# Re-homing one layer-0 query block in the phasor buffer, with the layer-1 phasor scratch moved into the memory key and value buffers and the early ring retuned

A Trainium2 kernel in raw Bass, reviewed for correctness before it was run.

## The reference

~~~python
import math
import jax, jax.numpy as jnp
from jax import lax
import numpy as np
D_MODEL = 1024
BATCH = 1
SEQ = 256
DEPTH = 2
N_MEM = 256
D_MIX = D_MODEL
D_CONV = D_MIX // 4
D_ATTN = D_MIX // 2
D_SSM = D_MIX // 4
ATTN_HEAD_DIM = 64
ATTN_HEADS = D_ATTN // ATTN_HEAD_DIM
SB_BLOCK = 128
CONV_WIDTH = 31
SSM_GROUP = 16
SSM_GROUPS = D_SSM // SSM_GROUP
SSM_STATE = 64
MEM_HEADS = 4
MEM_HEAD_DIM = D_MODEL // MEM_HEADS
PEER_HEADS = 8
PEER_KEYS = 128
PEER_EXPERTS = PEER_KEYS * PEER_KEYS
PEER_QDIM = 256
PEER_HALF = PEER_QDIM // 2
PEER_TOPK = 16
PEER_CHUNK = 128
D_IN = 2 * D_CONV + 3 * D_ATTN + D_SSM
EPS = 1e-6
kernel_name = 'hybrid_conv_sba_s5_peer_block'
def rmsnorm(x, g):
    x32 = x.astype(jnp.float32)
    y = x32 * lax.rsqrt(jnp.mean(x32 * x32, axis=-1, keepdims=True) + EPS)
    return (y * g.astype(jnp.float32)).astype(x.dtype)
def conformer_conv(u, conv_w, conv_b, ln_g, ln_b):
    val, gate = jnp.split(u, 2, axis=-1)
    y = val * jax.nn.sigmoid(gate)
    y = lax.conv_general_dilated(
        y, conv_w[:, None, :].astype(y.dtype), window_strides=(1,),
        padding=[(CONV_WIDTH - 1, 0)], dimension_numbers=('NWC', 'WIO', 'NWC'),
        feature_group_count=D_CONV) + conv_b
    y32 = y.astype(jnp.float32)
    mu = jnp.mean(y32, axis=-1, keepdims=True)
    var = jnp.mean(jnp.square(y32 - mu), axis=-1, keepdims=True)
    y32 = (y32 - mu) * lax.rsqrt(var + EPS) * ln_g.astype(jnp.float32) + ln_b.astype(jnp.float32)
    return jax.nn.silu(y32).astype(u.dtype)
def stick_breaking_attention(q, k, v):
    b, h, s, dh = q.shape
    n_blk = s // SB_BLOCK
    k32 = k.astype(jnp.float32)
    scale = 1.0 / math.sqrt(dh)
    key_pos = jnp.arange(s)
    def one_block(i):
        start = i * SB_BLOCK
        q_blk = lax.dynamic_slice_in_dim(q, start, SB_BLOCK, axis=2).astype(jnp.float32)
        z = jnp.einsum('bhqd,bhkd->bhqk', q_blk, k32) * scale
        q_pos = start + jnp.arange(SB_BLOCK)
        mask = key_pos[None, :] < q_pos[:, None]
        log_stay = jnp.where(mask, jax.nn.log_sigmoid(-z), 0.0)
        later = lax.cumsum(log_stay, axis=3, reverse=True) - log_stay
        a = jnp.where(mask, jnp.exp(jax.nn.log_sigmoid(z) + later), 0.0)
        return jnp.einsum('bhqk,bhkd->bhqd', a.astype(v.dtype), v)
    out = lax.map(one_block, jnp.arange(n_blk))
    return jnp.transpose(out, (1, 0, 3, 2, 4)).reshape(b, s, h * dh)
def _ssm_combine(c1, c2):
    a1, b1 = c1
    a2, b2 = c2
    return a1 * a2, a2 * b1 + b2
def s5_ssm(u, lam_re, lam_im, log_dt, b_re, b_im, c_re, c_im, d_skip, glu_w, glu_b):
    bsz, s, _ = u.shape
    f32 = jnp.float32
    u32 = u.astype(f32)
    lam = lax.complex(jnp.minimum(lam_re.astype(f32), -1e-4), lam_im.astype(f32))
    dt = jnp.exp(log_dt.astype(f32))[:, None]
    lam_bar = jnp.exp(lam * dt)
    b_mat = lax.complex(b_re.astype(f32), b_im.astype(f32))
    b_bar = ((lam_bar - 1.0) / lam)[..., None] * b_mat
    c_mat = lax.complex(c_re.astype(f32), c_im.astype(f32))
    ug = u32.reshape(bsz, s, SSM_GROUPS, SSM_GROUP).astype(jnp.complex64)
    bu = jnp.einsum('bsgh,gph->sbgp', ug, b_bar)
    a = jnp.broadcast_to(lam_bar[None, None], (s, 1, SSM_GROUPS, SSM_STATE))
    _, states = lax.associative_scan(_ssm_combine, (a, bu), axis=0)
    y = jnp.einsum('sbgp,ghp->bsgh', states, c_mat).real.reshape(bsz, s, D_SSM)
    y = y + d_skip.astype(f32) * u32
    y = jax.nn.gelu(y)
    y = y * jax.nn.sigmoid(y @ glu_w.astype(f32) + glu_b.astype(f32))
    return y.astype(u.dtype)
def memory_cross_attention(h, mem_h, w_q, w_kv, w_o):
    b, s, _ = h.shape
    m = mem_h.shape[1]
    q = (h @ w_q).reshape(b, s, MEM_HEADS, MEM_HEAD_DIM)
    k, v = jnp.split(mem_h @ w_kv, 2, axis=-1)
    k = k.reshape(b, m, MEM_HEADS, MEM_HEAD_DIM)
    v = v.reshape(b, m, MEM_HEADS, MEM_HEAD_DIM)
    scores = jnp.einsum('bshd,bmhd->bhsm', q.astype(jnp.float32), k.astype(jnp.float32))
    p = jax.nn.softmax(scores / math.sqrt(MEM_HEAD_DIM), axis=-1)
    o = jnp.einsum('bhsm,bmhd->bshd', p.astype(v.dtype), v).reshape(b, s, D_MODEL)
    return o @ w_o
def peer_ffn(h, w_q, sub_keys, u_tab, v_tab):
    b, s, d = h.shape
    tokens = h.reshape(-1, PEER_CHUNK, d)
    def one_chunk(xc):
        q = (xc @ w_q).reshape(PEER_CHUNK, PEER_HEADS, 2, PEER_HALF)
        sc = jnp.einsum('chid,hikd->chik', q.astype(jnp.float32), sub_keys.astype(jnp.float32))
        top_s, top_i = lax.top_k(sc, PEER_TOPK)
        cand = top_s[:, :, 0, :, None] + top_s[:, :, 1, None, :]
        cand = cand.reshape(PEER_CHUNK, PEER_HEADS, PEER_TOPK * PEER_TOPK)
        best_s, best_c = lax.top_k(cand, PEER_TOPK)
        i1 = jnp.take_along_axis(top_i[:, :, 0], best_c // PEER_TOPK, axis=-1)
        i2 = jnp.take_along_axis(top_i[:, :, 1], best_c % PEER_TOPK, axis=-1)
        expert = i1 * PEER_KEYS + i2
        gate = jax.nn.softmax(best_s, axis=-1)
        u_e = jnp.take(u_tab, expert, axis=0)
        v_e = jnp.take(v_tab, expert, axis=0)
        act = jax.nn.gelu(jnp.einsum('chkd,cd->chk', u_e, xc).astype(jnp.float32))
        return jnp.einsum('chk,chkd->cd', (gate * act).astype(v_e.dtype), v_e)
    return lax.map(one_chunk, tokens).reshape(b, s, d)
def setup_inputs(seed: int = 0) -> dict:
    key = jax.random.key(seed)
    ks = iter(jax.random.split(key, 48))
    f32 = jnp.float32
    def nrm(shape, scale):
        return jax.random.normal(next(ks), shape, f32) * scale
    def gain(shape):
        return 1.0 + nrm(shape, 0.02)
    L = DEPTH
    G, P, H = SSM_GROUPS, SSM_STATE, SSM_GROUP
    return {
        'x': nrm((BATCH, SEQ, D_MODEL), 1.0),
        'mem': nrm((BATCH, N_MEM, D_MODEL), 1.0),
        'norm_mix_g': gain((L, D_MODEL)),
        'w_in': nrm((L, D_MODEL, D_IN), D_MODEL ** -0.5),
        'conv_w': nrm((L, CONV_WIDTH, D_CONV), CONV_WIDTH ** -0.5),
        'conv_b': nrm((L, D_CONV), 0.02),
        'conv_ln_g': gain((L, D_CONV)),
        'conv_ln_b': nrm((L, D_CONV), 0.02),
        'ssm_lambda_re': -0.5 + nrm((L, G, P), 0.01),
        'ssm_lambda_im': math.pi * jnp.arange(P, dtype=f32) + nrm((L, G, P), 0.01),
        'ssm_log_dt': jax.random.uniform(next(ks), (L, G), f32, math.log(1e-3), math.log(1e-1)),
        'ssm_b_re': nrm((L, G, P, H), (2.0 * H) ** -0.5),
        'ssm_b_im': nrm((L, G, P, H), (2.0 * H) ** -0.5),
        'ssm_c_re': nrm((L, G, H, P), (2.0 * P) ** -0.5),
        'ssm_c_im': nrm((L, G, H, P), (2.0 * P) ** -0.5),
        'ssm_d': nrm((L, D_SSM), 1.0),
        'ssm_glu_w': nrm((L, D_SSM, D_SSM), D_SSM ** -0.5),
        'ssm_glu_b': nrm((L, D_SSM), 0.02),
        'grp_norm_g': gain((L, D_MIX)),
        'w_out': nrm((L, D_MIX, D_MODEL), D_MIX ** -0.5),
        'norm_mem_g': gain((L, D_MODEL)),
        'mem_norm_g': gain((L, D_MODEL)),
        'w_mq': nrm((L, D_MODEL, D_MODEL), D_MODEL ** -0.5),
        'w_mkv': nrm((L, D_MODEL, 2 * D_MODEL), D_MODEL ** -0.5),
        'w_mo': nrm((L, D_MODEL, D_MODEL), D_MODEL ** -0.5),
        'norm_ffn_g': gain((L, D_MODEL)),
        'peer_wq': nrm((L, D_MODEL, PEER_HEADS * PEER_QDIM), D_MODEL ** -0.5),
        'peer_sub_keys': nrm((L, PEER_HEADS, 2, PEER_KEYS, PEER_HALF), PEER_HALF ** -0.5),
        'peer_u': nrm((L, PEER_EXPERTS, D_MODEL), D_MODEL ** -0.5),
        'peer_v': nrm((L, PEER_EXPERTS, D_MODEL), 0.5),
        'final_norm_g': gain((D_MODEL,)),
    }
def reference(x, mem, norm_mix_g, w_in, conv_w, conv_b, conv_ln_g, conv_ln_b,
              ssm_lambda_re, ssm_lambda_im, ssm_log_dt, ssm_b_re, ssm_b_im,
              ssm_c_re, ssm_c_im, ssm_d, ssm_glu_w, ssm_glu_b, grp_norm_g, w_out,
              norm_mem_g, mem_norm_g, w_mq, w_mkv, w_mo, norm_ffn_g, peer_wq,
              peer_sub_keys, peer_u, peer_v, final_norm_g):
    b, s, _ = x.shape
    for l in range(DEPTH):
        h = rmsnorm(x, norm_mix_g[l])
        proj = h @ w_in[l]
        p_conv, p_attn, p_ssm = jnp.split(proj, [2 * D_CONV, 2 * D_CONV + 3 * D_ATTN], axis=-1)
        y_conv = conformer_conv(p_conv, conv_w[l], conv_b[l], conv_ln_g[l], conv_ln_b[l])
        q, k, v = jnp.split(p_attn, 3, axis=-1)
        q = q.reshape(b, s, ATTN_HEADS, ATTN_HEAD_DIM).transpose(0, 2, 1, 3)
        k = k.reshape(b, s, ATTN_HEADS, ATTN_HEAD_DIM).transpose(0, 2, 1, 3)
        v = v.reshape(b, s, ATTN_HEADS, ATTN_HEAD_DIM).transpose(0, 2, 1, 3)
        y_attn = stick_breaking_attention(q, k, v)
        y_ssm = s5_ssm(p_ssm, ssm_lambda_re[l], ssm_lambda_im[l], ssm_log_dt[l],
                       ssm_b_re[l], ssm_b_im[l], ssm_c_re[l], ssm_c_im[l], ssm_d[l],
                       ssm_glu_w[l], ssm_glu_b[l])
        g = grp_norm_g[l]
        y = jnp.concatenate([
            rmsnorm(y_conv, g[:D_CONV]),
            rmsnorm(y_attn, g[D_CONV:D_CONV + D_ATTN]),
            rmsnorm(y_ssm, g[D_CONV + D_ATTN:]),
        ], axis=-1)
        x = x + y @ w_out[l]
        x = x + memory_cross_attention(rmsnorm(x, norm_mem_g[l]), rmsnorm(mem, mem_norm_g[l]),
                                       w_mq[l], w_mkv[l], w_mo[l])
        x = x + peer_ffn(rmsnorm(x, norm_ffn_g[l]), peer_wq[l], peer_sub_keys[l],
                         peer_u[l], peer_v[l])
    return rmsnorm(x, final_norm_g)
_drawn_inputs = setup_inputs
def setup_inputs(seed=0):
    import zlib
    import numpy as np
    out = dict(_drawn_inputs(seed))
    spreads = {}
    factors = {'ssm_lambda_re': 7.879,
     'ssm_glu_b': 3.126,
     'norm_mem_g': 3.785,
     'mem_norm_g': 3.515,
     'final_norm_g': 2.763}
    for name, (base, spread) in spreads.items():
        noise = np.random.default_rng([zlib.crc32(name.encode()), seed]).standard_normal(out[name].shape)
        drawn = base * np.exp(spread * noise) if base else spread * noise
        out[name] = __import__('jax').numpy.asarray(drawn.astype(out[name].dtype))
    for name, factor in factors.items():
        out[name] = (out[name] * factor).astype(out[name].dtype)
    return out
~~~

## The kernel before

This version passed the check below.

Parts that the change does not touch are left out, as marked.

~~~python
import math
import concourse.bass as bass
from concourse import mybir
from contextlib import ExitStack
F32 = mybir.dt.float32
BF16 = mybir.dt.bfloat16
U32 = mybir.dt.uint32
I32 = mybir.dt.int32
ALU = mybir.AluOpType
ACT = mybir.ActivationFunctionType
AXX = mybir.AxisListType.X
P = 128
S = 256
NC = S // P
D = 1024
KT = D // P
L = 2
M = 256
EPS = 1e-6
CH = 256
CT = CH // P
TAPS = 31
HALO = TAPS - 1
AH, AD = 8, 64
G, GH, GP = 16, 16, 64
ST = G * GP // P
MH, MD = 4, 256
PH, NK, TOP = 8, 128, 16
EXPERTS = NK * NK
BIG = 1e30
GONE = -3e38
MAGIC = 1.5 * 2 ** 23
TURN = 6.2831845
PI2 = (6.28125, 0.0019350051879882812, 3.019916050561733e-07)
BW = 256
LIN = (["u", "val", "gate"] + ["q"] * 2 + ["k"] * 2 + ["v"] * 2 + ["mk"] * 4 + ["mv"] * 4
       + ["out"] * 4 + ["mq"] * 4 + ["mo"] * 4 + ["wq"] * 8)
NLIN = len(LIN)
NBLK = NLIN + 1
FIRST = {s: LIN.index(s) for s in LIN}
PRM, _at = {}, 0
for _n, _w in (("conv_w", CT * TAPS), ("conv_b", 2), ("ln_g", 2), ("ln_b", 2), ("ssm_d", 2), ("glu_b", 2),
               ("grp_g", KT), ("mix_g", KT), ("mem_g", KT), ("memn_g", KT), ("ffn_g", KT), ("lam_re", ST), ("lam_im", ST),
               ("log_dt", ST), ("b", 512), ("c", 512), ("glu_w", 512)):
    PRM[_n] = (_at, _at + _w)
    _at += _w
NPRM = _at
NVEC = PRM["b"][0]
RING = 3
EARLY = 33
WIDE = 10
AHEAD = 1
STAY = 2
POCKET = WIDE + STAY + 2
SLOTS = 9
DIAGS = 4
WARM = 3
TP = P + 1
PER = PH * TOP
NST = L * NC
NG = NST * PER
G0 = 100
BEGIN = [0] + [G0 + PER * i + 4 for i in range(NST - 1)]
LAST = G0 + NG + 8
NEVER = 10 ** 9
LATER = [0] + [5] * (NST - 1)
def att_tick(ci, g, step):
    return BEGIN[ci] + 31 + 4 * g + step if ci else (30, 31, 32, 32, 33, 34, 35, 36)[step] + 3 * g
KEYS_AT = [[15, 15] + [13 + i * 27 // 18 for i in range(2, 14)] + [32, 32, 34, 35, 37, 38] + [40 + i for i in range(8)]
           + [53 + i for i in range(4)],
           [113 + i * 3 // 4 for i in range(32)]]
MIX_AT = [6 + i if i < 6 else 12 + (i - 6) * 3 // 2 for i in range(18)]
MQ_AT = [59 + i * 3 // 2 for i in range(8)]
SSM_LATER = [6, 0, 0, 0]
HEADS = [[0, 1, 2, 3], [7, 0, 6, 1, 4, 2, 5, 3], [0, 1, 2, 3, 4], [7, 0, 1, 2, 6, 5, 3, 4]]
KEPT = [[4, 5], [3, 4]]
POCKETS = [[6], [6, 5]]
WQ_AT = [[89, 91, 93, 95], [94 + i * 5 // 2 for i in range(8)],
         [94 + 4 * i for i in range(5)], [94, 98] + [106 + 8 * i for i in range(6)]]
def late_heads(ci):
    if ci % NC == 0:
        return []
    return [(h, TOP * h - 25) for h in range(PH) if h not in HEADS[ci - 1]]
def turned_anew(ci, h):
    return h == late_heads(ci)[0][0] or (ci, h) == (1, PH - 1)
TAKER = ["vector" if (n < 16 or 104 <= n < 144) and n % 8 in (2, 4, 7)
         or n < NG - PER and 44 <= n % PER < 60 and n % 4 == 2 else "tensor" for n in range(NG)]
TAKEN = [TAKER[:n].count(TAKER[n]) for n in range(NG)]
FINAL = [G0 + PER * (NST - 1) + 14, G0 + PER * NST + 3]
SINGLE = NG - 4
HELD = {2: 8, 3: 7}
SLOT = [n % 7 for n in range(20)] + [(6, 8, 0, 1, 7, 2, 3, 4, 5)[n % 9] for n in range(NG - 20)]
USED = [SLOT[:n].count(SLOT[n]) for n in range(NG)]
def in_slot_before(n):
    return max(k for k in range(n) if SLOT[k] == SLOT[n])
def back(ap):
    (pstep, pn), (step, n) = ap.ap
    return bass.AP(ap.tensor, ap.offset + step * (n - 1), [[pstep, pn], [-step, n]])
# ... lines 99 to 104 left out
def build(nc, x_d, mem_d, blocks_d, prm_d, rows_d, experts0_d, experts1_d, out_d):
    ctx = ExitStack()
    with ctx:
        def sb(name, shape, dt=F32):
            return ctx.enter_context(nc.sbuf_tensor(name, shape, dt))
        def sem(name):
            return ctx.enter_context(nc.semaphore(name))
        x = sb("x", [P, NC, D])
        slots = sb("slots", [P, SLOTS, 2 * D])
        ring = sb("ring", [P, RING, KT * BW])
        kept = sb("kept", [P, STAY, KT * BW])
        prm = sb("prm", [P, NPRM])
        keys = sb("keys", [P, 2 * PH, NK])
        scores = sb("scores", [P, PH, 2 * NK])
        htok = sb("htok", [P, 2, D])
        T = sb("phasor", [P, ST, 2, TP])
        cneg = sb("cneg", [P, ST, 32])
        kv = sb("kv", [P, KT * BW])
        kT = kv[:, 0:4 * S].rearrange("p (t s) -> p t s", t=4)
        vt = kv[:, 4 * S:].rearrange("p (c n) -> p c n", c=NC)
        memK = sb("memK", [P, KT, M])
        memV = sb("memV", [P, 2, D])
        hT = sb("hT", [P, KT, P])
        W_ = sb("w", [P, 2 * ST * TP])
# ... lines 129 to 140 left out
        iota16 = sb("iota16", [P, TOP])
        times = sb("times", [P, TP])
        diag = sb("diag", [P, DIAGS, P])
        sp_ = sb("ssm_small", [P, 20, ST])
        powi = sb("powi", [P, ST], I32)
        wend = sb("wend", [P, ST, 2])
        ini = sb("ini", [P, ST, 2])
        ss = sb("ss", [P, 1])
        root = sb("root", [P, 1])
# ... lines 150 to 173 left out
        cand, cand2 = cands[:, 0:TOP * TOP], cands[:, TOP * TOP:]
        oneh = cands[:, :].rearrange("p (i a b) -> p i a b", i=2, a=TOP)
        cur2 = cand2.rearrange("p (i n) -> p i n", i=2)
        cand8 = cand[:, 0:64]
        firsth = diag[:, 0:2, :].rearrange("p i (a b) -> p i a b", a=8)
        best = sb("best", [P, 2, TOP])
        nbest = sb("nbest", [P, 2, 1])
        bestc = sb("bestc", [P, TOP], U32)
        bab = sb("bab", [P, 2, TOP], U32)
        i12 = sb("i12", [P, 2, TOP])
        idx = [sb(f"expert{j}", [P, TOP], U32) for j in range(2)]
        gexp = sb("gexp", [P, 2, TOP])
        gsum = sb("gsum", [P, 2, 1])
        ginv = sb("ginv", [P, 2, 1])
        dot = sb("dot", [P, 2, TOP])
        gel = sb("gel", [P, 2, TOP])
        coef = sb("coef", [P, 2, TOP])
        yT = hT
        W = W_[:, 0:2 * ST * P].rearrange("p (t r s) -> p t r s", t=ST, r=2)
        W2 = W.rearrange("p (a t) r s -> p a t r s", a=2)
        T2 = T[:, :, :, :].rearrange("p (a t) r s -> p a t r s", a=2)
        near = W_[:, 0:ST * TP].rearrange("p (t s) -> p t s", t=ST)
        phase = W_[:, ST * TP:2 * ST * TP].rearrange("p (t s) -> p t s", t=ST)
        cfg = [[home[:, i * 512:(i + 1) * 512].rearrange("p (t r n) -> p t r n", t=ST, r=2) for i in range(2)]
               for home in (htok[:, 0, :], W_)]
        sq = W_[:, 0:KT * P].rearrange("p (t s) -> p t s", t=KT)
        pr = pr_[:, :].rearrange("p (b i t r s) -> p b i t r s", b=2, i=2, t=2, r=2)
        moT = pr_[:, 0:1024].rearrange("p (t s) -> p t s", t=KT)
        mqT = pr_[:, 1024:2048].rearrange("p (t s) -> p t s", t=KT)
        ys, cacc, sgl, lnt = va, sg, uT, qT[:, 0:CT, :]
        flat = slots[:, :, :].rearrange("p s n -> p (s n)")
        memX = [flat[:, 0:2048].rearrange("p (m d) -> p m d", m=2),
                pr_[:, :].rearrange("p (m d) -> p m d", m=2)]
        memH = [flat[:, 2048:4096].rearrange("p (t s) -> p t s", t=KT),
                W_[:, 0:2048].rearrange("p (t s) -> p t s", t=KT)]
        outs = [W_[:, 0:1024], pr_[:, 0:1024]]
        spot = [(flat, 0)] + [(pr_, 0)] * (NST - 1)
        sns = [home[:, a:a + 512].rearrange("p (h n) -> p h n", h=2) for home, a in spot]
        sps = [home[:, a + 512:a + 1024].rearrange("p (h n) -> p h n", h=2) for home, a in spot]
        aTs = [home[:, a + 1024:a + 2048].rearrange("p (e h k s) -> p e h k s", e=2, h=2, k=2) for home, a in spot]
        remains = [htok[:, ci % 2, 0:2 * (S + 1)].rearrange("p (h n) -> p h n", h=2) for ci in range(NST)]
        mE = W_[:, 0:1024].rearrange("p (h m) -> p h m", h=MH)
        rowT = hT[:, :, :].rearrange("p t s -> p (t s)")
        mPT = rowT.rearrange("p (h m s) -> p h m s", h=MH, m=2)
        pqT = qT[:, :, :].rearrange("p (b t) s -> p b t s", b=2)
        squares, squares1, squaresM = rowT, htok[:, 1, :], W_[:, ST * TP:ST * TP + D]
        bank = [ctx.enter_context(nc.psum_tensor(f"bank{i}", [P, 512], F32)) for i in range(8)]
        def prm_of(name):
# ... lines 222 to 226 left out
        Bl = prm_of("b").rearrange("p (a r n) -> p a r n", a=2, r=2)
        Cl = prm_of("c").rearrange("p (t r n) -> p t r n", t=ST, r=2)
        gluw = prm_of("glu_w").rearrange("p (k n) -> p k n", k=CT)
        const_ok = sem("const_ok")
# ... lines 231 to 262 left out
        y_used = sem("y_used")
        cbar_ready = sem("cbar_ready")
        ssm_gelu = sem("ssm_gelu")
        ssm_gated = sem("ssm_gated")
# ... lines 267 to 292 left out
        first_part = sem("first_part")
        final_rs = sem("final_rs")
        out_left = sem("out_left")
        out_right = sem("out_right")
        stored = sem("stored")
        turn = {}
        order, spots, free_at = [], [], {}
        second = []
        stays = {}
        def place(ci, what):
            l, c = divmod(ci, NC)
            h = what - FIRST["wq"]
            if c == 0 and h in KEPT[l]:
                return WIDE + KEPT[l].index(h)
            if c == 0 and h in POCKETS[l]:
                return POCKET + POCKETS[l].index(h)
            if ci == 1 and what < 2:
                return WIDE + STAY + what
            if ci == 1 and what in HELD:
                return place_of_slot(HELD[what])
            r = sum(p < WIDE for p, _ in spots) - sum(l == 0 and c and n in HELD for (l, n), c in zip(order, second))
            if EARLY - 7 <= r < EARLY - 1:
                r += RING if r < EARLY - 4 else -RING
            return (r + AHEAD) % WIDE if r < EARLY else (r - EARLY) % RING
        def lain(j):
            p, n = spots[j]
            return spots.index((p, n - 1)) if n else None
        def slot_at(p):
            return 2 + (p - RING + 4) % (WIDE - RING)
        def place_of_slot(s):
            return next(p for p in range(RING, WIDE) if slot_at(p) == s)
        def home(p):
            if p < RING:
                return ring[:, p, :]
            if p < WIDE:
                return slots[:, slot_at(p), :]
            if p < WIDE + STAY:
                return kept[:, p - WIDE, :]
            if p < POCKET:
                return (W_, pr_)[p - WIDE - STAY][:, 0:KT * BW]
            if p == POCKET:
                return kv[:, :]
            return T[:, :, :, :].rearrange("p t r s -> p (t r s)")[:, 0:KT * BW]
        lateT = W_[:, 1024:2048].rearrange("p (t s) -> p t s", t=KT)
        def late_home(ci, h):
            return hT if (ci, h) == (1, PH - 1) else lateT
        block = ctx.enter_context(nc.Block())
        @block.tensor
        def _(eng):
# ... lines 342 to 352 left out
            def take(ci, what, whole=True):
                l, c = divmod(ci, NC)
                if c and (l, what) in stays:
                    j = stays[l, what]
                    return home(spots[j][0]), j
                p = place(ci, what)
                j = len(order)
                spots.append((p, sum(p == q for q, _ in spots)))
                order.append((l, what))
                second.append(c)
                if c == 0 and what >= FIRST["wq"] and (what - FIRST["wq"] in KEPT[l]
                                                       or what - FIRST["wq"] not in HEADS[ci]):
                    stays[l, what] = j
                if whole:
                    eng.wait_ge(loaded[p], 16 * (spots[j][1] + 1))
                return home(p), j
            def free_with(j, b):
                free_at[j] = (filled[b], contents[b])
# ... lines 371 to 441 left out
            def ssm(ci):
# ... lines 443 to 460 left out
                for pair in ((0, 1), (2,), (3,)) if ci else ((0, 1), (2, 3)):
                    j = pair[-1]
                    yield at + 27 + 2 * j
                    if pair[0] == 0:
                        fill(by, ("ssm y", ci))
                        eng.wait_ge(cbar_ready, 3 * (l + 1))
                    eng.wait_ge(turned, 2 * (4 * ci + j + 1))
                    for a in range(2):
# ... lines 469 to 602 left out
            def mem_part(ci):
# ... lines 604 to 606 left out
                eng.wait_ge(norm_diag, 2 * ci + 2)
                norm_turn(ci, "mem norm", squares)
                for n in range(4):
                    yield at + MQ_AT[2 * n]
                    b = 2 + n % 2
                    if n == 0:
                        read_out(("mem norm", 0, ci))
                    fill(b, ("mq", n, ci))
                    w, j = take(ci, FIRST["mq"] + n)
                    w = w.rearrange("p (k n) -> p k n", k=KT)
                    free_with(j, b)
                    half(b, w, hT, 0, ("mem norm", 1, ci) if n == 0 else None)
                    yield at + MQ_AT[2 * n + 1]
                    half(b, w, hT, 1).then_inc(filled[b], 1)
            def mem_attention(ci):
                l, c = divmod(ci, NC)
                at = BEGIN[ci] + LATER[ci]
                for j in range(2):
# ... lines 625 to 627 left out
                    if j == 0:
                        for n in range(4):
                            read_out(("mk", n, l))
                    fill(5 + j, ("mem s", j, ci))
                    for h in range(2):
                        for i in range(2):
                            t = 4 * j + 2 * h + i
                            last = mm(bank[5 + j][:, h * M:(h + 1) * M], mqT[:, t, :], memK[:, t, :],
                                      start=i == 0, stop=i == 1)
                    last.then_inc(filled[5 + j], 1)
                    yield at + 69 + 6 * j
                    eng.wait_ge(mem_prob, 2 * (2 * ci + j + 1))
                    fill(7, ("mem t", j, ci))
                    for h in range(2):
                        for m in range(2):
# ... lines 643 to 645 left out
                    yield at + 71 + 6 * j
                    read_out(("mem t", j, ci))
                    if j == 0:
                        for i in range(2):
                            for m in range(2):
                                read_out(("mv", i, m, l))
                    fill(4, ("mem o", j, ci))
                    for h in range(2):
                        hh = 2 * j + h
                        for i in range(2):
                            for m in range(2):
                                last = mm(bank[4][:, (2 * h + i) * P:(2 * h + i + 1) * P],
                                          memV[:, m, hh * MD + i * P:hh * MD + (i + 1) * P], mPT[:, hh, m, :],
                                          start=m == 0, stop=m == 1)
                    last.then_inc(filled[4], 1)
# ... lines 661 to 897 left out
        def _(eng):
# ... lines 899 to 922 left out
            for j in issue:
# ... lines 924 to 964 left out
                if j == 0:
                    left = KT * BW // 2
                    nc.sync.dma_start(home(p)[:, 0:left], blocks_d[n, :, 0:left]).then_inc(u_left, 16)
                    nc.sync.dma_start(prm[:, 0:NVEC], prm_d[0, :, 0:NVEC]).then_inc(prm_in, 16)
                    nc.sync.dma_start(home(p)[:, left:], blocks_d[n, :, left:]).then_inc(loaded[p], 16)
                    continue
                nc.sync.dma_start(home(p), blocks_d[l * NBLK + n, :, :]).then_inc(loaded[p], 16)
            full(("gain", 1, NST - 1))
            eng.wait_ge(dot_ready, NG - PER + 4)
# ... lines 974 to 985 left out
        def _(eng):
# ... lines 987 to 991 left out
            nc.gpsimd.memset(mask[:, :], 0.0).then_inc(const_ok, 1)
            nc.gpsimd.iota(times[:, :], pattern=[[1, TP]], base=0, channel_multiplier=0,
                           allow_small_or_imprecise_dtypes=True).then_inc(const_ok, 1)
            nc.gpsimd.iota(iota16[:, :], pattern=[[1, TOP]], base=0, channel_multiplier=0,
# ... lines 996 to 1003 left out
            for n in range(NG):
# ... lines 1005 to 1013 left out
                elif s >= 2:
                    done, count = free_at[max(j for j in range(len(order))
                                              if RING <= spots[j][0] < WIDE and slot_at(spots[j][0]) == s)]
                    eng.wait_ge(done, count)
                nc.gpsimd.indirect_dma_start(
# ... lines 1019 to 1022 left out
        def _(eng):
# ... lines 1024 to 1169 left out
            def memory(ci):
# ... lines 1171 to 1180 left out
                for i in range(2):
                    yield at + 57 + i
                    with_gains(ci, "mem norm", "mem_g", i)
                for n in range(4):
                    yield at + MQ_AT[2 * n + 1] + 1
                    name = ("mq", n, ci)
                    done(act(mqT[:, 2 * n:2 * n + 2, :], pair_of(name), ACT.Copy), name)
            def mem_attention(ci):
                at = BEGIN[ci] + LATER[ci]
                for j in range(2):
# ... lines 1191 to 1193 left out
                    eng.wait_ge(mem_max, 2 * ci + j + 1)
                    name = ("mem s", j, ci)
                    src = full(name)
                    for h in range(2):
# ... lines 1198 to 1201 left out
                    yield at + 70 + 6 * j
                    name = ("mem t", j, ci)
                    done(act(mPT[:, 2 * j:2 * j + 2, :, :], full(name)[:, :].rearrange("p (h m s) -> p h m s", h=2, m=2),
                             ACT.Copy), name)
                    yield at + 72 + 6 * j
                    name = ("mem o", j, ci)
                    done(act(moT[:, 4 * j:4 * j + 4, :], full(name)[:, :].rearrange("p (t s) -> p t s", t=4),
                             ACT.Copy), name)
            def feed(ci):
# ... lines 1211 to 1220 left out
                if ci == 0:
# ... lines 1222 to 1230 left out
                    for i, part in enumerate("ab"):
                        yield at + 90 + i
                        name = ("wq " + part, 0, 0)
                        done(act(pqT[:, 0, i, :], full(name)[:, i * P:(i + 1) * P], ACT.Copy), name)
                    root_of_x(0, True)
# ... lines 1236 to 1239 left out
                else:
                    for i in range(2):
                        yield at + LATER[ci] + 88
                        name = ("ffn norm", i, ci)
                        done(act(hT[:, 4 * i:4 * i + 4, :], full(name)[:, :].rearrange("p (t s) -> p t s", t=4),
                                 ACT.Copy), name)
                heads = HEADS[ci]
                def scores_of(k):
                    g = heads[k]
# ... lines 1249 to 1252 left out
                for k in range(0 if ci else 1, len(heads) + 1):
# ... lines 1254 to 1256 left out
                    if k < len(heads):
                        yield at + WQ_AT[ci][k] + 2
                        name = ("wq", heads[k], ci)
                        done(act(pqT[:, k % 2, :, :], pair_of(name), ACT.Copy), name)
                    if ci == NST - 1 and k < len(heads):
# ... lines 1262 to 1266 left out
            def late_queries(ci):
                at, before = BEGIN[ci], ci - 1
                for h, tick in late_heads(ci):
                    if turned_anew(ci, h):
                        yield at + tick - 3
                        if late_home(ci, h) is hT:
                            full(("mem o", 1, ci))
                        else:
                            full(("ssm y", ci))
# ... lines 1276 to 1279 left out
                    yield at + tick + 2
                    name = ("wq", h, before)
                    done(act(pqT[:, h % 2, :, :], pair_of(name), ACT.Copy), name)
                    yield at + tick + 4
# ... lines 1284 to 1287 left out
            def mem_keys(l):
# ... lines 1289 to 1297 left out
                for m in range(2):
                    yield at + ((10, 11) if l == 0 else (100, 103))[m]
                    if m == 0:
                        eng.wait_ge(mem_rs, l + 1)
                    act(memX[l][:, m, :], memX[l][:, m, :], ACT.Copy, scale=mrs[:, m:m + 1]).then_inc(mem_scaled, 1)
                    for i in range(2):
                        yield at + ((12, 14) if l == 0 else (102, 105))[m]
                        name = ("mem x", m, i, l)
                        src = full(name)
                        if m == 0 and i == 0:
                            eng.wait_ge(prm_in, 16 * (l + 1))
                        for a in range(4):
                            k = 4 * i + a
                            last = act(memH[l][:, k, m * P:(m + 1) * P], src[:, a * P:(a + 1) * P], ACT.Copy,
                                       scale=gain("memn_g", k))
                        done(last, name)
                for i in range(4):
                    yield at + KEYS_AT[l][4 * i + 3] + 1
                    name = ("mk", i, l)
                    src = full(name)[:, :].rearrange("p (a n) -> p a n", a=2)
                    done(act(memK[:, 2 * i:2 * i + 2, :], src, ACT.Copy), name)
                for i in range(2):
                    for m in range(2):
                        yield at + KEYS_AT[l][16 + 8 * i + 5 + 2 * m] + 1
                        name = ("mv", i, m, l)
                        done(act(memV[:, m, i * 512:(i + 1) * 512], full(name)[:, :], ACT.Copy), name)
            def phasors(l):
                at = BEGIN[l]
                for n, i in enumerate((1, 0)):
                    yield at + (15 + n if l == 0 else SETUP_TICK[1](ANGLE_OP[1]) + 1)
                    eng.wait_ge(angle_ready, 2 * l + n + 1)
                    act(T[:, :, i, :], T[:, :, i, :], ACT.Sin, scale=TURN).then_inc(phasor_ready, 1)
            def gates():
                for q in range(NST * PH):
                    yield route_tick(q, BEST_OP) + (1 if q else 0)
                    j = q % 2
                    eng.wait_ge(best_ready, q + 1)
                    if q < len(HEADS[0]):
                        act(gexp[:, j, :], best[:, j, :], ACT.Exp, scale=rs0[:, :], bias=nbest[:, j, :],
                            accum_out=gsum[:, j, :]).then_inc(gexp_ready, 1)
                        if q == 0:
                            act(ahead1[:, :], zero[:, :], ACT.Gelu_apprx_tanh)
                    else:
                        act(nbest[:, j, :], best[:, j, 0:1], ACT.Copy, scale=-1.0).then_inc(best_negated, 1)
                        eng.wait_ge(best_negated, q - len(HEADS[0]) + 1)
                        act(gexp[:, j, :], best[:, j, :], ACT.Exp, bias=nbest[:, j, :], accum_out=gsum[:, j, :])\
                            .then_inc(gexp_ready, 1)
            def final(c):
                yield FINAL[c]
                root_ahead()
                for i in range(2):
                    h = slice(i * 512, (i + 1) * 512)
                    eng.wait_ge(x_added, 2 * (NST - NC + c) + i + 1)
                    act(htok[:, 0, h], x[:, c, h], ACT.Square, accum_out=fss[:, i:i + 1]).then_inc(half_squared, 1)
                eng.wait_ge(half_squared, 2 * c + 2)
                eng.wait_ge(first_part, c + 1)
# ... lines 1354 to 1406 left out
        def _(eng):
# ... lines 1408 to 1437 left out
                    yield stt(dst, dst, c, r, ALU.add, ALU.mult)
                yield v.tensor_scalar(powi[:, :], k, 127.0, 8388608.0, ALU.add, ALU.mult)
                yield stt(dst, dst, 1.0, powi[:, :].bitcast(F32), ALU.add, ALU.mult)
            lre, lim, dt, ang, turns = sm(0), sm(1), sm(2), sm(3), sm(6)
            uhi, ulo, decay = sm(7), sm(8), sm(9)
            def setup_ops(l):
                yield v.tensor_scalar(lre, prm_of("lam_re"), -1e-4, None, ALU.min)
                yield v.tensor_copy(lim, prm_of("lam_im"))
                yield from exp_small(dt, prm_of("log_dt"), sm(4), sm(5))
                yield v.tensor_tensor(sm(10), lre, dt, ALU.mult)
                yield from exp_small(decay, sm(10), sm(4), sm(5))
                yield v.tensor_tensor(ang, lim, dt, ALU.mult)
                yield v.tensor_scalar(turns, ang, 1 / (2 * math.pi), MAGIC, ALU.mult, ALU.add)
                yield v.tensor_scalar(turns, turns, -MAGIC, None, ALU.add)
                for c in PI2:
                    yield stt(ang, turns, -c, ang, ALU.mult, ALU.add)
                yield v.tensor_scalar(uhi, ang, 1 / (2 * math.pi), MAGIC * 2 ** -12, ALU.mult, ALU.add)
                yield v.tensor_scalar(uhi, uhi, -MAGIC * 2 ** -12, None, ALU.add)
                for c in PI2:
                    yield stt(ang, uhi, -c, ang, ALU.mult, ALU.add)
                yield v.tensor_scalar(ulo, ang, 1 / (2 * math.pi), None, ALU.mult)
                if l:
                    full(("mem t", 1, 1))
                every = times[:, :].unsqueeze(1).to_broadcast([P, ST, TP])
                yield v.tensor_tensor(phase, every, uhi.unsqueeze(2).to_broadcast([P, ST, TP]), ALU.mult)
                yield v.tensor_scalar(near, phase, MAGIC, None, ALU.add)
                yield v.tensor_scalar(near, near, -MAGIC, None, ALU.add)
                yield v.tensor_tensor(phase, phase, near, ALU.subtract)
                yield v.tensor_tensor(near, every, ulo.unsqueeze(2).to_broadcast([P, ST, TP]), ALU.mult)
                yield v.tensor_tensor(phase, phase, near, ALU.add)
                for q, i in ((0.0, 1), (0.25, 0)):
                    yield v.tensor_scalar(near, phase, q, MAGIC, ALU.add, ALU.add)
                    yield v.tensor_scalar(near, near, -MAGIC, None, ALU.add)
                    stt(T[:, :, i, :], phase, q, near, ALU.add, ALU.subtract).then_inc(angle_ready, 1)
                    eng.wait_ge(angle_ready, 2 * l + 2 - i)
                    yield None
                yield None
                eng.wait_ge(phasor_ready, 2 * (l + 1))
                eng.wait_ge(mats_in, 16 * (l + 1))
                co, si = T[:, :, 0, 1], T[:, :, 1, 1]
                fr, fi = sm(13), sm(14)
                yield v.tensor_tensor(sm(15), decay, co, ALU.mult)
                yield v.tensor_scalar(sm(15), sm(15), -1.0, None, ALU.add)
                yield v.tensor_tensor(sm(16), decay, si, ALU.mult)
                yield v.tensor_tensor(sm(17), lre, lre, ALU.mult)
                yield v.tensor_tensor(sm(18), lim, lim, ALU.mult)
                yield v.tensor_tensor(sm(17), sm(17), sm(18), ALU.add)
                yield v.reciprocal(sm(17), sm(17))
                yield v.tensor_tensor(fr, sm(15), lre, ALU.mult)
                yield v.tensor_tensor(sm(18), sm(16), lim, ALU.mult)
                yield v.tensor_tensor(fr, fr, sm(18), ALU.add)
                yield v.tensor_tensor(fr, fr, sm(17), ALU.mult)
# ... lines 1490 to 1493 left out
                cf, cg = cfg[l]
                yield v.tensor_tensor(cf, Cl[:, :, :, :], fr.unsqueeze(2).unsqueeze(3).to_broadcast([P, ST, 2, 32]),
                                      ALU.mult)
                yield v.tensor_tensor(cg, Cl[:, :, :, :], fi.unsqueeze(2).unsqueeze(3).to_broadcast([P, ST, 2, 32]),
                                      ALU.mult)
                v.tensor_tensor(Cl[:, :, 0, :], cf[:, :, 0, :], cg[:, :, 1, :], ALU.subtract).then_inc(cbar_ready, 1)
                v.tensor_tensor(cneg[:, :, :], cg[:, :, 1, :], cf[:, :, 0, :], ALU.subtract).then_inc(cbar_ready, 1)
                stt(Cl[:, :, 1, :], cg[:, :, 0, :], -1.0, cf[:, :, 1, :], ALU.mult, ALU.subtract)\
                    .then_inc(cbar_ready, 1)
            def setup(l):
                at = BEGIN[l]
                n = 0
                yield at + SETUP_TICK[l](0)
                if l == 0:
                    eng.wait_ge(const_ok, CONSTS)
                eng.wait_ge(prm_in, 16 * (l + 1))
                for ins in setup_ops(l):
                    if ins is not None:
                        step(ins)
                    n += 1
                    yield at + SETUP_TICK[l](n)
            def norms(ci):
                l, c = divmod(ci, NC)
# ... lines 1517 to 1546 left out
                for i in range(2):
                    h = slice(i * 512, (i + 1) * 512)
                    name = ("gain", i, ci)
                    src = full(name)
                    done(stt(htok[:, ci % 2, h], x[:, c, h], rs[:, :], src[:, :]), name)
            def mem_norm(l):
                if l == 0:
                    yield BEGIN[l] + 8
                    eng.wait_ge(mem_in, 16)
                    for m in range(2):
                        v.tensor_tensor_reduce(out=htok[:, 0, :], in0=memX[0][:, m, :], in1=memX[0][:, m, :],
                                               scale=1.0, scalar=0.0, op0=ALU.mult, op1=ALU.add,
                                               accum_out=mss[:, m:m + 1]).then_inc(mem_squared, 1)
# ... lines 1560 to 1700 left out
            def mem_attention(ci):
                c = ci % NC
                at = BEGIN[ci] + LATER[ci]
                for j in range(2):
                    yield at + 66 + 6 * j
                    src = full(("mem s", j, ci))[:, :].rearrange("p (h m) -> p h m", h=2)
                    step(v.tensor_reduce(mmax[:, 2 * j:2 * j + 2], src, AXX, ALU.max))
                    v.tensor_scalar(mmax[:, 2 * j:2 * j + 2], mmax[:, 2 * j:2 * j + 2], -(MD ** -0.5), None, ALU.mult)\
                        .then_inc(mem_max, 1)
                    yield at + 68 + 6 * j
                    read_out(("mem s", j, ci))
                    step(v.reciprocal(minv[:, 2 * j:2 * j + 2], msum[:, 2 * j:2 * j + 2]))
                    for h in range(2 * j, 2 * j + 2):
# ... lines 1714 to 1735 left out
            def route_ops(q):
# ... lines 1737 to 1771 left out
                last = v.max(best[:, j, 8:16], cand2)
                if q < len(HEADS[0]):
                    yield last
                    v.tensor_scalar(nbest[:, j, :], best[:, j, 0:1], rs0[:, :], -1.0, ALU.mult, ALU.mult)\
# ... lines 1776 to 1785 left out
            def first_eight():
# ... lines 1787 to 1808 left out
                for k in range(2):
                    h = slice(k * 512, (k + 1) * 512)
                    name = ("gain", k, 0)
                    gains_of = full(name)
                    done(stt(htok[:, 0, h], x[:, 0, h], rs0[:, :], gains_of[:, :]), name)
                    read_out(name)
                yield from last_eight(i, src)
# ... lines 1816 to 1840 left out
            def dot_of(n):
# ... lines 1842 to 1844 left out
                eng.wait_ge(arrived[s], 16 * (USED[n] + 1))
                v.tensor_tensor_reduce(out=slots[:, s, 0:D], in0=slots[:, s, 0:D], in1=htok[:, ph % 2, :],
                                       scale=1.0, scalar=0.0, op0=ALU.mult, op1=ALU.add,
                                       accum_out=dot[:, q % 2, k:k + 1]).then_inc(dot_ready, 1)
# ... lines 1849 to 1910 left out
                    add_to_x(ph)
                if 0 <= n < NG and n % TOP == 0:
                    gate_factor(n // TOP)
                if 0 <= n < NG:
                    dot_of(n)
                if 2 <= n <= NG + 1 and TAKER[n - 2] == "vector" and n % 2 == 0:
                    add_slot(n - 2)
                go_on(strands, tick)
                go_on(route, tick)
                if 2 <= n <= NG and n % 2 == 0 and TAKER[n - 1] == "vector":
                    add_slot(n - 1)
CONSTS = 11
BEST_OP = 8
def route_tick(q, n):
    if q == 0:
        return 94
    if q == 1:
        return G0 + (n - 1) * 3 // 4
    if q == PH * (NST - 1) or q % PH not in HEADS[q // PH]:
        return G0 + TOP * (q - 1) + 1 + (n - 1) // 2
    return G0 + TOP * (q - 1) - 6 + (n - 1)
SETUP_TICK = [lambda n: 2 if n < 6 else 5 if n < 16 else 6 + n // 8 if n < 56 else 20, lambda n: 71 + n // 3 if n < 56 else 92 + (n - 56) // 4]
ANGLE_OP = (51, 54)
def kernel(**inputs):
    import numpy as np
    import concourse.bacc as bacc
    from concourse import mybir
    from concourse.bass_utils import run_bass_kernel_spmd as run
    a = {k: np.asarray(v) for k, v in inputs.items()}
    def tiles(w):
        return np.swapaxes(w.reshape(*w.shape[:-1], -1, P), -1, -2)
    w = a["w_in"]
    o = 2 * CH
    qw, kw, vw = (w[:, :, o + i * 512:o + (i + 1) * 512] for i in range(3))
    def columns(*ws):
        m = np.concatenate(ws, axis=2)
        n = m.shape[2] // BW
        return m.reshape(L, KT, P, n, BW).transpose(0, 3, 2, 1, 4).reshape(L, n, P, KT * BW)
    def wide(m):
        n = m.shape[2] // 512
        return m.reshape(L, 2, KT // 2, P, n, 512).transpose(0, 4, 1, 3, 2, 5).reshape(L, 2 * n, P, KT * BW)
    def rows(m):
        return m.reshape(L, KT // 2, 2, P, D).transpose(0, 1, 3, 2, 4).reshape(L, KT // 2, P, 2 * D)
# ... lines 1954 to 1959 left out
    bd = np.zeros((L, 4, 2, GH, 2, 2, 2, GP), np.float32)
    c = np.stack([a["ssm_c_re"], a["ssm_c_im"]], 1).reshape(L, 2, ST, 2, GH, GP)
    cd = np.zeros((L, 2, GP, ST, 2, 2, GH), np.float32)
    for g in range(2):
        bd[:, :, g, :, :, :, g, :] = b[:, :, :, :, g].transpose(0, 3, 5, 2, 1, 4)
# ... lines 1965 to 1980 left out
    experts = np.concatenate([a["peer_u"], a["peer_v"]], axis=2)
    arrays = {"x_rows": np.ascontiguousarray(a["x"][0]), "mem_rows": np.ascontiguousarray(a["mem"][0]),
              "w_blocks": blocks, "small": prm, "gain_rows": gains}
    for l in range(L):
        arrays[f"expert_rows{l}"] = np.ascontiguousarray(experts[l])
    nc = bacc.Bacc("TRN2", target_bir_lowering=False, num_devices=1, dynamic_dma_scratch_size=4096)
    args = [nc.dram_tensor(n, v.shape, mybir.dt.from_np(v.dtype), kind="ExternalInput").ap()
            for n, v in arrays.items()]
    out = nc.dram_tensor("out_rows", (S, D), mybir.dt.float32, kind="ExternalOutput").ap()
# ... lines 1990 to 1993 left out
~~~

## The change

One more layer-0 `wq` head should survive from the first token chunk to the second, so that it is not fetched twice. Heads 3 and 4 now sit in `kept`, and head 5 goes into the phasor tensor `T` once chunk 1's scan is done with it, as layer 1 already does. Layer 1's phasor setup therefore starts writing `T` only after head 5's last product. Its scratch moves from `W_` to `memK` and `memV`, which are idle between the layers, and `EARLY`, `HEADS[1]` and `SETUP_TICK` follow.

~~~diff
--- before.py
+++ after.py
@@ -46,9 +46,9 @@
     _at += _w
 NPRM = _at
 NVEC = PRM["b"][0]
 RING = 3
-EARLY = 33
+EARLY = 32
 WIDE = 10
 AHEAD = 1
 STAY = 2
 POCKET = WIDE + STAY + 2
@@ -71,11 +71,11 @@
            [113 + i * 3 // 4 for i in range(32)]]
 MIX_AT = [6 + i if i < 6 else 12 + (i - 6) * 3 // 2 for i in range(18)]
 MQ_AT = [59 + i * 3 // 2 for i in range(8)]
 SSM_LATER = [6, 0, 0, 0]
-HEADS = [[0, 1, 2, 3], [7, 0, 6, 1, 4, 2, 5, 3], [0, 1, 2, 3, 4], [7, 0, 1, 2, 6, 5, 3, 4]]
-KEPT = [[4, 5], [3, 4]]
-POCKETS = [[6], [6, 5]]
+HEADS = [[0, 1, 2, 3], [7, 5, 0, 6, 1, 4, 2, 3], [0, 1, 2, 3, 4], [7, 0, 1, 2, 6, 5, 3, 4]]
+KEPT = [[3, 4], [3, 4]]
+POCKETS = [[6, 5], [6, 5]]
 WQ_AT = [[89, 91, 93, 95], [94 + i * 5 // 2 for i in range(8)],
          [94 + 4 * i for i in range(5)], [94, 98] + [106 + 8 * i for i in range(6)]]
 def late_heads(ci):
     if ci % NC == 0:
@@ -191,12 +191,14 @@
         yT = hT
         W = W_[:, 0:2 * ST * P].rearrange("p (t r s) -> p t r s", t=ST, r=2)
         W2 = W.rearrange("p (a t) r s -> p a t r s", a=2)
         T2 = T[:, :, :, :].rearrange("p (a t) r s -> p a t r s", a=2)
-        near = W_[:, 0:ST * TP].rearrange("p (t s) -> p t s", t=ST)
-        phase = W_[:, ST * TP:2 * ST * TP].rearrange("p (t s) -> p t s", t=ST)
+        memKf = memK[:, :, :].rearrange("p t s -> p (t s)")
+        memVf = memV[:, :, :].rearrange("p m d -> p (m d)")
+        nears = [home[:, 0:ST * TP].rearrange("p (t s) -> p t s", t=ST) for home in (W_, memKf)]
+        phases = [home[:, a:a + ST * TP].rearrange("p (t s) -> p t s", t=ST) for home, a in ((W_, ST * TP), (memVf, 0))]
         cfg = [[home[:, i * 512:(i + 1) * 512].rearrange("p (t r n) -> p t r n", t=ST, r=2) for i in range(2)]
-               for home in (htok[:, 0, :], W_)]
+               for home in (htok[:, 0, :], memVf)]
         sq = W_[:, 0:KT * P].rearrange("p (t s) -> p t s", t=KT)
         pr = pr_[:, :].rearrange("p (b i t r s) -> p b i t r s", b=2, i=2, t=2, r=2)
         moT = pr_[:, 0:1024].rearrange("p (t s) -> p t s", t=KT)
         mqT = pr_[:, 1024:2048].rearrange("p (t s) -> p t s", t=KT)
@@ -310,10 +312,10 @@
                 return WIDE + STAY + what
             if ci == 1 and what in HELD:
                 return place_of_slot(HELD[what])
             r = sum(p < WIDE for p, _ in spots) - sum(l == 0 and c and n in HELD for (l, n), c in zip(order, second))
-            if EARLY - 7 <= r < EARLY - 1:
-                r += RING if r < EARLY - 4 else -RING
+            if EARLY - 2 * RING <= r < EARLY:
+                r += RING if r < EARLY - RING else -RING
             return (r + AHEAD) % WIDE if r < EARLY else (r - EARLY) % RING
         def lain(j):
             p, n = spots[j]
             return spots.index((p, n - 1)) if n else None
@@ -1318,8 +1320,10 @@
                     done(act(memK[:, 2 * i:2 * i + 2, :], src, ACT.Copy), name)
                 for i in range(2):
                     for m in range(2):
                         yield at + KEYS_AT[l][16 + 8 * i + 5 + 2 * m] + 1
+                        if i == 0 and m == 0:
+                            eng.wait_ge(cbar_ready, 3 * (l + 1))
                         name = ("mv", i, m, l)
                         done(act(memV[:, m, i * 512:(i + 1) * 512], full(name)[:, :], ACT.Copy), name)
             def phasors(l):
                 at = BEGIN[l]
@@ -1455,17 +1459,20 @@
                 yield v.tensor_scalar(uhi, uhi, -MAGIC * 2 ** -12, None, ALU.add)
                 for c in PI2:
                     yield stt(ang, uhi, -c, ang, ALU.mult, ALU.add)
                 yield v.tensor_scalar(ulo, ang, 1 / (2 * math.pi), None, ALU.mult)
+                near, phase = nears[l], phases[l]
                 if l:
-                    full(("mem t", 1, 1))
+                    full(("mem o", 1, 1))
                 every = times[:, :].unsqueeze(1).to_broadcast([P, ST, TP])
                 yield v.tensor_tensor(phase, every, uhi.unsqueeze(2).to_broadcast([P, ST, TP]), ALU.mult)
                 yield v.tensor_scalar(near, phase, MAGIC, None, ALU.add)
                 yield v.tensor_scalar(near, near, -MAGIC, None, ALU.add)
                 yield v.tensor_tensor(phase, phase, near, ALU.subtract)
                 yield v.tensor_tensor(near, every, ulo.unsqueeze(2).to_broadcast([P, ST, TP]), ALU.mult)
                 yield v.tensor_tensor(phase, phase, near, ALU.add)
+                if l:
+                    full(("wq", POCKETS[0][1], 1))
                 for q, i in ((0.0, 1), (0.25, 0)):
                     yield v.tensor_scalar(near, phase, q, MAGIC, ALU.add, ALU.add)
                     yield v.tensor_scalar(near, near, -MAGIC, None, ALU.add)
                     stt(T[:, :, i, :], phase, q, near, ALU.add, ALU.subtract).then_inc(angle_ready, 1)
@@ -1928,9 +1935,9 @@
         return G0 + (n - 1) * 3 // 4
     if q == PH * (NST - 1) or q % PH not in HEADS[q // PH]:
         return G0 + TOP * (q - 1) + 1 + (n - 1) // 2
     return G0 + TOP * (q - 1) - 6 + (n - 1)
-SETUP_TICK = [lambda n: 2 if n < 6 else 5 if n < 16 else 6 + n // 8 if n < 56 else 20, lambda n: 71 + n // 3 if n < 56 else 92 + (n - 56) // 4]
+SETUP_TICK = [lambda n: 2 if n < 6 else 5 if n < 16 else 6 + n // 8 if n < 56 else 20, lambda n: 71 + n // 3 if n < 49 else 98 + (n - 49) // 3 if n < 56 else 102 + (n - 56) // 4]
 ANGLE_OP = (51, 54)
 def kernel(**inputs):
     import numpy as np
     import concourse.bacc as bacc
~~~

## The check

The check is the build for the chip, then a run in the instruction-level simulator with its race detector on. The run must end, and the outputs must be finite and agree with the reference within bounds. The ways it can end:

A. it passes
B. a data race: two accesses to the same memory (SBUF, PSUM or DRAM) that nothing orders, a PSUM bank conflict among them
C. a semaphore race: a wait that different increments can meet, or an increment or clear that is not ordered with a wait and can change what the wait sees
D. deadlock or hang: instructions wait on each other for ever, whether the build finds the cycle, the simulator stops, or the run times out
E. NaN or inf turns up in an output or on the way
F. wrong values: finite, but they differ from the reference by more than the check allows
G. a read of memory that was never written or still holds another tile's data, or an access out of bounds
H. the build refuses the kernel: no space, an operand or instruction that the hardware rules do not allow, or a check of the builder such as low-precision accumulation
I. the chip stops the program with an error

## The review, before the run

**Phasor buffer `T`, new tenant.** `place` sends layer-0 head 5 to `POCKET + 1`, whose home is 2048 of the 2064 columns of `T`. `late_heads(1)` takes it at tick 55. It `stays` because 5 is not in `HEADS[0]`, and chunk 1 uses it again at `WQ_AT[1][1]` = 96.
- The next writer is layer 1's setup, whose first `T` write is op 51, at tick 98.
- Before it stands `full(("wq", POCKETS[0][1], 1))`, that is `("wq", 5, 1)`, which the tensor engine fills at about 96–97. Matmuls complete in program order (the Trainium skill, "TensorE: Matmul & The Clock Gate"), so the tick-55 product is covered too.
- The load of `T` must follow chunk 1's scan. That wait is in the sync lines not shown. Layer 1 already loads head 5 into `T` at the same relative tick of chunk 3, so a wait written per layer serves. One fixed to the last chunk would hang.

**Scratch in `memK` and `memV`.** Both slices are 8·129 = 1032 columns of 2048.
- Layer-0 readers end with `("mem o", 1, 1)` at 5 + 77 = 82. `full(("mem o", 1, 1))` precedes the first `phase` op, which is op 43 at tick 85. The `memK` reads of "mem s" come earlier on the same tensor engine.
- The next `memK` writer is the scalar `mk` copy at 116. The scalar stream waits `angle_ready` up to 4 at tick 100, and that fourth increment belongs to the last op that reads `near` and `phase`.
- The next `memV` writer is the `mv` copy at 129. The new `eng.wait_ge(cbar_ready, 3 * (l + 1))` needs 6, and exactly three increments per layer come from the last ops that read `cf` and `cg`.
- `cfg[1]` overlaps `phases[1]`. Both are used by the vector engine, and the `angle_ready` wait orders the last read of `phase` before `cf` is written.
- For layer 0 the added wait is for 3 at scalar tick 42. The vector reaches it around 20, and tensor `ssm(0)` already needs it at 35.

**Setup ticks.** `ANGLE_OP = (51, 54)` puts the loop start at op 49. Ops 49–51 fall at 98, 52–54 at 99, the empty yield at 100, and op 56 at 102. The Sin acts fall at 99 + 1 = 100. The ticks never go backwards.

**Placement.** The ring blocks of chunk 0 are 29 plus heads 0–2, so 32 equals `EARLY`.
- The old swap covered r = 26..31 with its split at 29. `EARLY - 2 * RING` and `EARLY - RING` give the same numbers, so `mo` 1–3 still land in places 0–2 and heads 0–2 in 7–9.
- Only place 3 (slot 6) loses head 3. The gather's `free_at[max(...)]` then finds `mq` 1.
- After that, `(r - EARLY) % RING` starts at 0 as before. The `HELD` places 4 and 5 are unaffected.
- Kept head 3 is both in `HEADS[0]` and in `KEPT[0]`, a pattern layer 1 already uses.

**`W_`.** It loses vector writers. `memH[1]` at 102 now has fewer conflicts, and the wait that replaced "mem t" is later in the same tensor order.

**Deadlock.** Head 0 slips from index 1 to index 2 of `HEADS[1]`, so its product is at 99 and its scalar copy at 101. If the scores follow at +4, as in the late path, they arrive at 103.
- Routing of q = 8 starts near 100 + 112 − 6 = 206, which is relative tick 102, so the vector may wait one or two ticks.
- This closes a cycle only if the scalar or tensor engine, before that copy, needs a vector result after that point. `dot_of` and the strands of the tick precede `route`.
- The even-tick pairing of `add_slot` suggests that the scalar takes the pair 106/107 at 208, after the copy.
- The wait for `("wq", 5, 1)` at 98 points to earlier ticks only.

**Numerics, shapes, uninitialised reads.** The arithmetic is unchanged. `phase` and `near` are fully written before they are read, and `full` only adds waits on counters that the tensor engine alone raises.

**Least trust:** the unseen sync wait for `POCKET + 1`, now exercised for layer 0, and next the tighter start of q = 8.

A 69%, B 8%, C 2%, D 13%, E 1%, F 3%, G 2%, H 1%, I 1%
Forecast: A.

## The result

The version deadlocked.

~~~text
DeadlockException: Deadlock detected!
simulate(): machine quiescent with 51 timeline(s) still parked — deadlock:
  core 0 I-11938: parked on SemWait { wait: SyncWait { sync_type: semaphore, id: 147, ant_name: Some("emptied5"), wait_mode: sem_ge_imm, wait_value: Some(25), wait_reg: None }, receive_overhead_ns: 7 }
  core 0 I-11939: parked on DeviceAcquire { device: Engine { engine: DVE, component: WAIT_STAGE }, role: OTHER, parts: DeviceParts { mask: 65535, mode: 0 } }
  core 0 I-11941: parked on DeviceAcquire { device: Engine { engine: DVE, component: WAIT_STAGE }, role: OTHER, parts: DeviceParts { mask: 65535, mode: 0 } }
  core 0 I-11942: parked on DeviceAcquire { device: Engine { engine: DVE, component: WAIT_STAGE }, role: OTHER, parts: DeviceParts { mask: 65535, mode: 0 } }
  core 0 I-11944: parked on DeviceAcquire { device: Engine { engine: DVE, component: WAIT_STAGE }, role: OTHER, parts: DeviceParts { mask: 65535, mode: 0 } }
  core 0 I-11946: parked on DeviceAcquire { device: Engine { engine: DVE, component: WAIT_STAGE }, role: OTHER, parts: DeviceParts { mask: 65535, mode: 0 } }
  core 0 I-11948: parked on DeviceAcquire { device: Engine { engine: DVE, component: WAIT_STAGE }, role: OTHER, parts: DeviceParts { mask: 65535, mode: 0 } }
  core 0 I-11950: parked on DeviceAcquire { device: Engine { engine: DVE, component: WAIT_STAGE }, role: OTHER, parts: DeviceParts { mask: 65535, mode: 0 } }
  core 0 I-14646: parked on DeviceAcquire { device: Engine { engine: DVE, component: WAIT_STAGE }, role: OTHER, parts: DeviceParts { mask: 65535, mode: 0 } }
  core 0 I-1830: parked on DeviceAcquire { device: Engine { engine: PE, component: WAIT_STAGE }, role: OTHER, parts: DeviceParts { mask: 65535, mode: 0 } }
  core 0 I-1830: parked on SemWait { wait: SyncWait { sync_type: semaphore, id: 194, ant_name: Some("diag_ready"), wait_mode: sem_ge_imm, wait_value: Some(97), wait_reg: None }, receive_overhead_ns: 29 }
  core 0 I-1831: parked on DeviceAcquire { device: Engine { engine: PE, component: WAIT_STAGE }, role: OTHER, parts: DeviceParts { mask: 65535, mode: 0 } }
  core 0 I-1833: parked on DeviceAcquire { device: Engine { engine: PE, component: WAIT_STAGE }, role: OTHER, parts: DeviceParts { mask: 65535, mode: 0 } }
  core 0 I-1834: parked on DeviceAcquire { device: Engine { engine: PE, component: WAIT_STAGE }, role: OTHER, parts: DeviceParts { mask: 65535, mode: 0 } }
  core 0 I-1835: parked on DeviceAcquire { device: Engine { engine: PE, component: WAIT_STAGE }, role: OTHER, parts: DeviceParts { mask: 65535, mode: 0 } }
[cut]
~~~

## The repair

A later version passed the same check. Against the failing version:

~~~diff
--- before.py
+++ after.py
@@ -66,19 +66,19 @@
 LATER = [0] + [5] * (NST - 1)
 def att_tick(ci, g, step):
     return BEGIN[ci] + 31 + 4 * g + step if ci else (30, 31, 32, 32, 33, 34, 35, 36)[step] + 3 * g
 KEYS_AT = [[15, 15] + [13 + i * 27 // 18 for i in range(2, 14)] + [32, 32, 34, 35, 37, 38] + [40 + i for i in range(8)]
            + [53 + i for i in range(4)],
            [113 + i * 3 // 4 for i in range(32)]]
 MIX_AT = [6 + i if i < 6 else 12 + (i - 6) * 3 // 2 for i in range(18)]
 MQ_AT = [59 + i * 3 // 2 for i in range(8)]
 SSM_LATER = [6, 0, 0, 0]
-HEADS = [[0, 1, 2, 3], [7, 5, 0, 6, 1, 4, 2, 3], [0, 1, 2, 3, 4], [7, 0, 1, 2, 6, 5, 3, 4]]
+HEADS = [[0, 1, 2, 3], [5, 0, 7, 6, 1, 4, 2, 3], [0, 1, 2, 3, 4], [7, 0, 1, 2, 6, 5, 3, 4]]
 KEPT = [[3, 4], [3, 4]]
 POCKETS = [[6, 5], [6, 5]]
 WQ_AT = [[89, 91, 93, 95], [94 + i * 5 // 2 for i in range(8)],
          [94 + 4 * i for i in range(5)], [94, 98] + [106 + 8 * i for i in range(6)]]
 def late_heads(ci):
     if ci % NC == 0:
         return []
     return [(h, TOP * h - 25) for h in range(PH) if h not in HEADS[ci - 1]]
 def turned_anew(ci, h):
~~~

## Why

The line at fault is `HEADS = [[0, 1, 2, 3], [7, 5, 0, 6, 1, 4, 2, 3], ...]`. To bring head 5 forward, it pushes head 0 of chunk 1 from index 1 to index 2. Nothing moves the vector engine's routing of head 0 to match.

**The ticks.** `BEGIN[1]` is 104. `WQ_AT[1]` gives 94, 96, 99, 101 for the first four indices, so head 0's product slips from tick 200 to 203. The scalar copy into `pqT` stands at +2, so it slips from 202 to 205. If the scores are evacuated at +4, as the late path suggests, they slip from 204 to 207.

Routing of chunk 1's head 0 is q = 8. `route_tick` returns `G0 + TOP * (q - 1) - 6 + (n - 1)`, which is 206 at n = 1. On that +4, the scores were therefore two ticks ahead of their reader and are now about one tick behind.

**Vector order.** At tick 206 the stream issues `dot_of(106)`, then the strands, then `go_on(route, tick)`, where q = 8 needs head 0's scores. `dot_of(107)` comes at tick 207, behind that wait.

**Tensor order.** The tool shows PE at `diag_ready` ≥ 97. If each tensor-taken slot raises it once, that value is `TAKEN[n] + 1`. Below 107 the vector takes 2, 4, 7, 10, 12, 15, then 46, 50, 54, 58, then 106. That is 11, so `TAKEN[107]` is 96 and the wait belongs to slot 107. Its factor comes from the dot of slot 107.

**The cycle.** On this reading the vector, at the start of q = 8, waits for bank 5 to be emptied (`emptied5`, 25). The emptying of head 0's scores stands behind slot-107 work on the tensor engine, the scalar engine or both. Slot 107 needs `dot_of(107)`, which stands behind the vector's wait.

The one printed vector wait in this chunk for bank 5 to be emptied, `read_out(("mem s", j, ci))` with j = 0, stands at 104 + 5 + 68 = 177. That is slot 77, too early to leave PE at slot 107.

**The repair** changes only `HEADS[1]`, to `[5, 0, 7, 6, 1, 4, 2, 3]`. Head 0 is back at index 1, with its product at 200 and, on the same +4, its scores at 204, before 206. This restores the order in which the engines meet, so it is a cure and does not silence the check.

Head 5 at index 0 keeps the new wait `full(("wq", POCKETS[0][1], 1))` fed. That wait stands at op 49, chunk tick 98, while the product is at 94. The plain order `[7, 0, 5, ...]` would put head 5 at 99, behind that wait, and would invite a second inversion (not run). Head 7 loses nothing at index 2, because its routing (q = 15) starts at 318.

`EARLY`, `KEPT`, `POCKETS`, the swap in `place`, the scratch in `memK` and `memV`, the added waits and `SETUP_TICK` are unchanged in the version that passed. None of them fails the check by itself.

**Not settled.** The lines that evacuate the scores, name their bank and raise `diag_ready` are left out, and the tool text is cut before any scalar entry can be identified. So it is not shown whether the tensor product or the scalar copy of the scores is stuck behind slot 107, nor that the 25th emptying of bank 5 is head 0's scores.

## On a chip

A chip would hang as well: the wait is circular in the engines' own instruction order, so no timing resolves it. The Trainium skill ("Debugging Trainium Hangs") lists an unsatisfiable set of semaphore waits among the kernel-level causes of hangs. The kernel was not run on a chip.

## The review in hindsight

The review found the place and then argued it away. It computed scores at 103 against routing at "relative tick 102, so the vector may wait one or two ticks", named the exact condition for a cycle, and closed it with "The even-tick pairing of `add_slot` suggests that the scalar takes the pair 106/107 at 208, after the copy." That rests on the vector's code for a guess about the scalar's order, and it leaves out when the tensor engine reaches slot 107.

The printed lines already gave the alarm. Before the change the same arithmetic gives 100 against 102; after it, 103 against 102. With the scores at +4, a margin of +2 became −1, and `dot_of(107)` at tick 207 sits right behind the wait at 206. In streams issued by tick, a reader placed before its writer's tick blocks everything behind it, here the dots on which the other engines depend. No further line was needed to doubt the order.

"Least trust" then put the unseen sync wait first and this place second, although this one had a worked-out inversion. It gave D 13% and forecast A.

## What to carry to other kernels

When several in-order engines follow one tick schedule, recompute producer tick against consumer tick for every item whose position in a list moved, not only for the item the change is about. A margin that turns negative is no short stall if the waiting engine still owes later results that the producer needs first: list what stands behind the wait and who consumes it. A reordering may have to meet several deadlines at once, as heads 0 and 5 do here.
